# A change to a kernel

A Trainium2 kernel in Tile. Each change is traced through the code before it is run; then its result is given, and at the end why.

## The inputs

From the reference program:

~~~python
D_MODEL = 1024
BATCH = 1
SEQ = 512
DEPTH = 1
DEC_BATCH = 1
DEC_SEQ = 1024
PAST_LEN = 128
D_MIX = D_MODEL
D_ATTN = D_MIX // 2
D_POOL = D_MIX - D_ATTN
HEAD_DIM = 64
N_HEADS = D_ATTN // HEAD_DIM
N_KV_HEADS = 2
GROUP = N_HEADS // N_KV_HEADS
D_Q = N_HEADS * HEAD_DIM
D_KV = N_KV_HEADS * HEAD_DIM
POOL_WINDOWS = (2, 4, 8, 16)
N_POOL_GROUPS = len(POOL_WINDOWS)
POOL_GROUP_DIM = D_POOL // N_POOL_GROUPS
D_IN = D_Q + 2 * D_KV + D_POOL
D_FF = 4 * D_MODEL
GRID_W = 64
ROPE_THETA = 10000.0
Q_BLOCK = 128
EPS = 1e-6
N_MOD = 6
kernel_name = "hymba_attn_pool_encoder"
_first_inputs = setup_inputs
_drawn_inputs = setup_inputs
def setup_inputs(seed: int = 0) -> dict:
    key = jax.random.key(seed)
    ks = jax.random.split(key, 20)
    f32 = jnp.float32
    def nrm(k, shape, scale):
        return jax.random.normal(k, shape, f32) * scale
    def gain(k, shape):
        return 1.0 + 0.02 * jax.random.normal(k, shape, f32)
    return {
        "x_prompt": nrm(ks[0], (BATCH, SEQ, D_MODEL), 1.0),
        "x_sample": nrm(ks[1], (DEC_BATCH, DEC_SEQ, D_MODEL), 1.0),
        "c_prompt": nrm(ks[2], (BATCH, D_MODEL), 1.0),
        "c_sample": nrm(ks[3], (DEC_BATCH, D_MODEL), 1.0),
        "w_ada": nrm(ks[4], (DEPTH, D_MODEL, N_MOD * D_MODEL), 0.5 * D_MODEL ** -0.5),
        "b_ada": nrm(ks[5], (DEPTH, N_MOD * D_MODEL), 0.01),
        "g_pre_mix": gain(ks[6], (DEPTH, D_MODEL)),
        "g_post_mix": gain(ks[7], (DEPTH, D_MODEL)),
        "g_pre_mlp": gain(ks[8], (DEPTH, D_MODEL)),
        "g_post_mlp": gain(ks[9], (DEPTH, D_MODEL)),
        "w_in": nrm(ks[10], (DEPTH, D_MODEL, D_IN), D_MODEL ** -0.5),
        "g_q": gain(ks[11], (DEPTH, HEAD_DIM)),
        "g_k": gain(ks[12], (DEPTH, HEAD_DIM)),
        "w_pool": nrm(ks[13], (DEPTH, N_POOL_GROUPS, POOL_GROUP_DIM, POOL_GROUP_DIM), POOL_GROUP_DIM ** -0.5),
        "pool_scale": gain(ks[14], (DEPTH, D_POOL)),
        "w_out": nrm(ks[15], (DEPTH, D_MIX, D_MODEL), D_MIX ** -0.5),
        "w_ff1": nrm(ks[16], (DEPTH, D_MODEL, D_FF), D_MODEL ** -0.5),
        "w_ff2": nrm(ks[17], (DEPTH, D_FF, D_MODEL), D_FF ** -0.5),
    }
def setup_inputs(seed=0):
    import zlib
    import numpy as np
    out = dict(_first_inputs(seed))
    spreads = {}
    factors = {'b_ada': 3.901,
     'g_pre_mix': 8.0,
     'g_post_mix': 23.143,
     'g_pre_mlp': 98.729,
     'g_post_mlp': 105.773,
     'g_q': 118.64,
     'g_k': 121.396,
     'pool_scale': 68.161}
    for name, (base, spread) in spreads.items():
        noise = np.random.default_rng([zlib.crc32(name.encode()), seed]).standard_normal(out[name].shape)
        drawn = base * np.exp(spread * noise) if base else spread * noise
        out[name] = __import__('jax').numpy.asarray(drawn.astype(out[name].dtype))
    for name, factor in factors.items():
        out[name] = (out[name] * factor).astype(out[name].dtype)
    return out
def setup_inputs(seed=0):
    import zlib
    import numpy as np
    out = dict(_drawn_inputs(seed))
    spreads = {}
    factors = {'g_pre_mlp': 2.675, 'g_post_mlp': 2.771, 'g_q': 8.0, 'g_k': 8.0}
    for name, (base, spread) in spreads.items():
        noise = np.random.default_rng([zlib.crc32(name.encode()), seed]).standard_normal(out[name].shape)
        drawn = base * np.exp(spread * noise) if base else spread * noise
        out[name] = __import__('jax').numpy.asarray(drawn.astype(out[name].dtype))
    for name, factor in factors.items():
        out[name] = (out[name] * factor).astype(out[name].dtype)
    return out
~~~

## The kernel

This version passes the check below. Parts that the changes do not touch are left out, as marked.

~~~python
from contextlib import ExitStack
import concourse.bass as bass
import concourse.tile as tile
from concourse import mybir
from concourse._compat import with_exitstack
F32 = mybir.dt.float32
F32R = mybir.dt.float32r
I32 = mybir.dt.int32
BF16 = mybir.dt.bfloat16
AF = mybir.ActivationFunctionType
AL = mybir.AluOpType
AX = mybir.AxisListType
PSUM = bass.MemoryType.PSUM
KB = 8
NFB = 32
# ... lines 16 to 19 left out
def weave(fg, bgs):
    credit = [0.0] * len(bgs)
    for _ in fg:
        for i, (bg, rate) in enumerate(bgs):
            credit[i] += rate
            while credit[i] >= 1.0:
                credit[i] -= 1.0
                next(bg, None)
def drain(g):
    for _ in g:
        pass
def chain(*gs):
    for g in gs:
        yield from g
@with_exitstack
def hymba_encoder_layer(ctx, tc, xp, xs, ns_, vec, gqk, rope, edge, ident_in, w_ada_c,
# ... lines 36 to 41 left out
    def open_pool(name, bufs=1, **kw):
        g = tc.tile_pool(name=name, bufs=bufs, reuse_waits="tile", **kw)
        p = g.__enter__()
        return p, (lambda: g.__exit__(None, None, None))
    def open_each(prefix, n, **kw):
        ps = [open_pool(f"{prefix}{i}", **kw) for i in range(n)]
        def close():
            for _, c in reversed(ps):
                c()
        return [p for p, _ in ps], close
    const = ctx.enter_context(tc.tile_pool(name="const", bufs=1))
    rpool = ctx.enter_context(tc.tile_pool(name="rpool", bufs=2))
    st_p = ctx.enter_context(tc.tile_pool(name="stats", bufs=2))
    dram = ctx.enter_context(tc.tile_pool(name="dram", bufs=1, space=bass.MemoryType.DRAM))
# ... lines 56 to 64 left out
    f_d = dram.tile([7, 14, 128, 512], F32, name="f_d")
    fl_d = dram.tile([2, 4, 128, 512], F32, name="fl_d")
    s1_d = dram.tile([16, 128, 512], F32, name="s1_d")
    x1_d = {c: dram.tile([8, 128, T[c]], F32, name=f"x1_d{c}") for c in (0, 1)}
    dma = nc.sync.dma_start
    put = nc.scalar.dma_start
# ... lines 71 to 76 left out
    mod = const.tile([128, 48, 2], F32, name="mod")
    a_mix = const.tile([128, KB, 2], F32, name="a_mix")
    a_mlp = const.tile([128, KB, 2], F32, name="a_mlp")
# ... lines 80 to 91 left out
    def load_raw(src, n=1024):
        r = rpool.tile([128, 1024], F32, tag="raw", name="raw")
        dma(r[:, :n], src)
        return r
    wp_ = [None]
    def load_w(src, n=1024, dst=None):
        r = load_raw(src, n)
        if dst is None:
            fh, fl = (wp_[0].tile([128, 1024], F32R, tag=t, name=t)[:, :n] for t in ("wh", "wl"))
# ... lines 101 to 112 left out
    def mm_tile():
        return ps_mm.tile([128, 512], F32, tag="mm", name="mm")
    def block(ps, wh, wl, acts, ks=range(KB)):
# ... lines 116 to 125 left out
        for _ in range(3):
# ... lines 127 to 153 left out
        for i, sq in enumerate(sqs):
            square_sums(m, sq, i == 0, i == len(sqs) - 1)
        return norm_sums(m)
    def sumsq_add(ss, src, m, eng):
        sq = ss if m == 0 else st_p.tile([128, 512], F32, tag="sq", name="sq")[:, :src.shape[-1]]
        nc.scalar.activation(out=sq, in_=src, func=AF.Square)
        if 0 < m < KB - 1:
            eng.tensor_tensor(ss, ss, sq, AL.add)
        return sq
    def modulate(xt, R, a, sh, hh, hl, pin=False, eng=None):
        (eng or nc.vector).tensor_tensor(xt, xt, R, AL.mult)
        ins = nc.scalar.activation(out=xt, in_=xt, func=AF.Identity, bias=sh, scale=a)
# ... lines 166 to 169 left out
    def gemv_part(c, jb, r, cb, out):
        return nc.vector.tensor_tensor_reduce(out=out, in0=r, in1=cb, op0=AL.mult, op1=AL.add,
                                              scale=1.0, scalar=0.0, accum_out=mod[:, jb, c:c + 1])
# ... lines 173 to 187 left out
    def gemv_cols(c, cb, lo=16, hi=48, pool=None):
        late = []
# ... lines 190 to 207 left out
        for hf in range(2):
# ... lines 209 to 218 left out
    pq, pq_close = open_pool("pq", side="right")
    pd, pd_close = open_pool("pd", side="right")
    pc, pc_close = open_each("pc", 3, side="right")
    pa, pa_close = open_pool("pa")
# ... lines 223 to 262 left out
    def raw_tile():
        return rpool.tile([128, 1024], F32, tag="raw", name="raw")
    def make_h(c, hf, pool):
# ... lines 266 to 276 left out
        for k in range(KB):
# ... lines 278 to 284 left out
            modulate(x2[:, k % 2], R, a_mix[:, k, c:c + 1], mod[:, k, c:c + 1], hh, hl,
                     eng=nc.gpsimd if hf and k > 3 else nc.vector)
            h_t[c, hf, k] = (hh, hl)
            yield
    def evac(ps, t=None):
        t = st_p.tile([128, 512], F32, tag="ss", name="xT") if t is None else t
# ... lines 291 to 297 left out
    def qk_post(c, hf, xT, blk):
# ... lines 299 to 302 left out
        sq = st_p.tile([128, 512], F32, tag="sq", name="sqh")
# ... lines 304 to 316 left out
        t2 = tmp("t2", "t2")
# ... lines 318 to 351 left out
    def u_load(g, f, u):
        lo, hi = (8, 528) if f == 0 else (0, 520)
# ... lines 354 to 356 left out
    def u_post(c, g, buf=None):
        w = 2 << g
        hw = w // 2
        for f in range(NH[c]):
# ... lines 361 to 375 left out
            mx = u[:, 8:520]
# ... lines 377 to 387 left out
            po = st_p.tile([128, 512], F32, tag="sq", name="po")
# ... lines 389 to 392 left out
    def in_proj_p():
# ... lines 394 to 399 left out
        ss = st_p.tile([128, 512], F32, tag="ss", name="ss")
# ... lines 401 to 404 left out
        for k in range(KB):
            if k == 0:
                nc.scalar.activation(out=ss, in_=hp[k], func=AF.Square)
            else:
                sq = st_p.tile([128, 512], F32, tag="sq", name="sq")
# ... lines 410 to 412 left out
        late = []
# ... lines 414 to 418 left out
        for k in range(KB):
            g = []
            for jb in (k, 8 + k):
# ... lines 422 to 424 left out
                ins = gemv_part(0, jb, r, cb0, junk)
# ... lines 426 to 469 left out
    def in_proj_s():
        pend = []
        ws = {}
        for blk, hf in [(b, f) for f in range(2) for b in S_IN[:3]] + [(b, f) for b in S_IN[3:] for f in range(2)]:
            if hf == 0:
                ws[blk] = next_w()
            wh, wl = ws[blk]
# ... lines 477 to 491 left out
    def attention(c, pool):
# ... lines 493 to 497 left out
        def qk(u, h):
# ... lines 499 to 519 left out
            mx = st_p.tile([128, 1], F32, tag="amx", name="amx", bufs=3)
            den = st_p.tile([128, 1], F32, tag="aden", name="aden", bufs=3)
            nc.vector.tensor_reduce(mx, s[:, :n], AX.X, AL.max, negate=True)
            pr = pool.tile([128, n], F32, tag="p", name="p", bufs=3)
            nc.scalar.activation(out=pr, in_=s[:, :n], func=AF.Exp, bias=mx, accum_out=den)
            nc.vector.reciprocal(den, den)
            if h == 0:
                nc.scalar.activation(out=pr, in_=pr, func=AF.Copy, scale=den)
            else:
                nc.vector.tensor_scalar(pr, pr, den, None, op0=AL.mult)
            state[u][h] = pr
        def tr(u, h, f):
# ... lines 532 to 535 left out
            hi = state[u]["ph"][:, 4 * f:4 * f + 4, h, :]
            lo = state[u]["pl"][:, 4 * f:4 * f + 4, h, :]
            nc.scalar.activation(out=hi, in_=t, func=AF.Copy)
            nc.vector.tensor_tensor(lo, t, hi.bitcast(F32), AL.subtract)
        def pv(u):
            qb, j = units[u]
            kv = j // 2
            st = state.pop(u)
# ... lines 544 to 550 left out
            ao = pool.tile([128, 2, 128], F32, tag="ao", name="ao", bufs=2)
            nc.scalar.activation(out=ao, in_=x, func=AF.Copy)
            put(a_d[c][j].rearrange("h p d t -> (p d) h t")[:, :, qb * 128:(qb + 1) * 128], ao)
        nu = len(units)
        for i in range(2 * nu + 3):
# ... lines 556 to 562 left out
            if i >= 3 and i % 2 == 1:
                yield from pv((i - 3) // 2)
    ss_t = {}
    acc = {}
    hb = {}
    ring = [[], 0]
    land_ = [None, 0]
    def land():
        return land_[0].tile([128, 512], F32, tag="x", name="x", bufs=land_[1])
    def pair():
        pools, n = ring
        ring[1] += 1
        n %= sum(b for _, b in pools)
        for i, (pool, b) in enumerate(pools):
            if n < b:
                return tuple(pool.tile([128, 512], F32R, tag=f"f{t}{i}", name=f"f{t}", bufs=b) for t in "hl")
# ... lines 579 to 581 left out
    def out_proj(c, hf):
        sl = slice(hf * 512, (hf + 1) * 512)
        acts = {}
        for k in (4, 5, 6, 7, 0, 1, 2, 3):
            if k < 4:
                if k < 2:
                    r, r2 = acc[c, hf][2 * k:2 * k + 2]
                else:
                    t = raw_tile()
                    r, r2 = t[:, 0:512], t[:, 512:1024]
                for p, z in enumerate((r, r2)):
                    for h in range(2):
                        dma(z[h * 64:h * 64 + 64], a_d[c][k, h, p, :, sl])
                nc.gpsimd.tensor_tensor(r, r, r2, AL.add)
            else:
                r = acc[c, hf][k]
                dma(r, p_d[c][k - 4, :, sl])
            hh, hl = pair()
            nc.scalar.activation(out=hh, in_=r, func=AF.Copy)
            nc.vector.tensor_tensor(hl, r, hh.bitcast(F32), AL.subtract)
            acts[k] = (hh, hl)
        yield
        ss = st_p.tile([128, 512], F32, tag="ss", name="ss")
        for m in range(KB):
            wh, wl = next_w()
# ... lines 607 to 613 stand in the diff
        R = norm_vec(ss_t[c, hf])
        yield
        sqs = []
        if c == 0:
            sums = sums_tile()
        else:
            ss = st_p.tile([128, 512], F32, tag="ss", name="ss2")
        for m in range(KB):
            mx = acc[c, hf][m]
            xt = land()
            dma(xt, X[c][m, :, sl])
            nc.vector.scalar_tensor_tensor(mx, mx, gg_mix[:, m, c:c + 1], R, op0=AL.mult, op1=AL.mult)
            (nc.gpsimd if c == 0 and m in (3, 5, 7) else nc.vector).tensor_tensor(mx, mx, xt, AL.add)
            put(x1_d[c][m, :, sl], mx)
            if c == 0:
                nc.scalar.activation(out=xt, in_=mx, func=AF.Square)
                sqs.append(xt)
# ... lines 631 to 637 stand in the diff
                square_sums(sums, sqs[m], False, m == KB - 1)
            R2 = norm_sums(sums)
        else:
            R2 = norm_vec([ss, sq])
        yield
        if c == 1 and hf == 1:
            yield from combine_h(R2)
            return
        for m, (hh, hl) in enumerate(hi_lo(c, hf)):
            modulate(acc[c, hf][m], R2, a_mlp[:, m, c:c + 1], mod[:, 24 + m, c:c + 1], hh, hl)
            yield
    def ffn_ops(groups):
        ops = []
        g0 = done = 0
        for gi, G in enumerate(groups):
            first, last = gi == 0, gi == len(groups) - 1
            while done < min(g0 + G + 1, NFB):
                ops.append(((w_ff1[done],), done, None))
                done += 1
            for m in range(KB):
                ops.append(((w_ff2[m, :, g0:g0 + G, :], G * 128), None, (m, g0, G, first, last)))
            g0 += G
        return ops
    def sumsq_last(c, hf, m, t0, n, fin):
        a = acc[c, hf][m][:, t0:t0 + n]
        if m == 0 and t0 == 0:
            ss_t[c, hf] = st_p.tile([128, 512], F32, tag="ss", name="ssf")
        ss = ss_t[c, hf][:, t0:t0 + n]
        sq = sumsq_add(ss, a, m, nc.vector)
        if m == KB - 1:
            fin((c, hf, [ss, sq], t0, n))
    def ffn(c, ops, fin):
        f_t = {}
        for w, fb, cols in ops:
            wh, wl = next_w()
            ps = mm_tile()
            if fb is not None:
                yield from block(ps, wh, wl, hi_lo(c, 0))
                r = land()
                fh, fl = pair()
                nc.scalar.activation(out=r, in_=ps, func=AF.Relu)
                nc.scalar.activation(out=fh, in_=r, func=AF.Square)
                nc.gpsimd.tensor_tensor(r, r, r, AL.mult)
                nc.vector.tensor_tensor(fl, r, fh.bitcast(F32), AL.subtract)
                f_t[fb] = (fh, fl)
                continue
            m, g0, G, first, last = cols
            a = acc[c, 0][m]
            yield from block(ps, wh, wl, [f_t[g0 + i] for i in range(G)], range(G))
            if first:
                nc.scalar.activation(out=a, in_=ps, func=AF.Copy)
            else:
                nc.vector.tensor_tensor(a, a, ps, AL.add)
# ... lines 691 to 700 stand in the diff
        return stage_[0].tile([128, 512], F32, tag="x", name="x", bufs=12)
    def prod(ps, w, b, start=True):
        wh, wl = w
        n = len(b)
        for k, (bh, bl) in enumerate(b):
            for i, (x, y) in enumerate(((wh, bh), (wh, bl), (wl, bh))):
                nc.tensor.matmul(ps, lhsT=x[:, k, :], rhs=y, start=start and k == i == 0,
# ... lines 708 to 792 stand in the diff
            ps = [P1, P2] if early else ([] if late else [P1, P2]) + [P5, P6, P3, P7, P4]
            order += [(i, p, early, late) for p in ps]
# ... lines 795 to 829 stand in the diff
                if early:
                    dma(s1_d[i], s[1])
            if p == P2:
                c11 = stage()
# ... lines 834 to 867 stand in the diff
                    nc.vector.tensor_tensor(c21, ps, s.pop(("l", i)), AL.add)
                    square(c21, c21)
# ... lines 870 to 1020 stand in the diff
        steps = range(0, KB, g)
        xts = {}
        def load(m):
            xts[m] = land()
            dma(xts[m].rearrange("p (m t) -> p m t", m=g), x1_d[c][m:m + g, :, sl].rearrange("m p t -> p m t"))
        for m in steps[:lands]:
            load(m)
        R = norm_vec(sqs)
        yield
        for m in steps:
            if m not in xts:
                load(m)
            for i in range(g):
                a = acc[c, hf][m + i][:, t0:t0 + n]
                xt = xts[m][:, i * n:i * n + n]
                out = a if g == 1 else xt
                gg = gg_mlp[:, m + i, c:c + 1]
                if (m + i) % (2 if g == 1 else 3) == 1:
                    nc.scalar.activation(out=a, in_=a, func=AF.Copy, scale=gg)
                    nc.gpsimd.tensor_tensor(a, a, R, AL.mult)
                    nc.gpsimd.tensor_tensor(out, a, xt, AL.add)
                else:
                    nc.vector.scalar_tensor_tensor(a, a, gg, R, op0=AL.mult, op1=AL.mult)
                    nc.vector.tensor_tensor(out, a, xt, AL.add)
                yield
                yield
            dma(Y[c][m:m + g, :, sl].rearrange("m p t -> p m t"),
                (a if g == 1 else xts[m]).rearrange("p (m t) -> p m t", m=g))
    posts = []
    rest = []
    def run_posts():
        while posts:
            for _ in posts.pop(0):
                yield
    cb1 = pa.tile([128, 1024], F32, name="cb1")
    ip = in_proj_p()
    for _ in range(20):
        next(ip)
    setup_rest()
    weave(ip, [(chain(pre_norm(0), pre_norm(1)), 0.32)])
    for z in (pb_close, pa_close, pc_close, pd_close):
        z()
    wpool = ctx.enter_context(tc.tile_pool(name="wpool", bufs=3, reuse_waits="tile"))
    wp_[0] = wpool
    hs, hs_close = open_each("hs", 2 * KB)
    hs0, hs1 = hs[8:14] + hs[0:2], hs[2:8] + hs[14:16]
    w_seq += [(w_in[b],) for b in S_IN]
    w_seq += [(w_out[m],) for m in range(KB)]
    p_ops = ffn_ops([7, 7, 6, 6, 6])
    w_seq += [op[0] for op in p_ops]
    w_seq += [(w_out[m],) for _ in range(2) for m in range(KB)]
    def first_w(n):
        for _ in range(n):
            w_ready.append(load_w(*w_seq.pop(0)))
            yield
    weave(chain(first_w(1), make_h(1, 0, hs0), first_w(2)), [(rest[0], 0.5)])
    drain(rest[0])
    pq_close()
    drain(make_h(1, 1, hs1))
    att0, att0_close = open_pool("att0", side="right")
    bg = attention(0, att0)
    gv = gemv_cols(0, cb0, 16, 40, inp)
    gv = chain([0] * 5, gv)
    bg = chain([0] * 6, bg)
    weave(in_proj_s(), [(bg, 1.2), (gv, 0.28)])
    drain(bg)
    drain(gv)
    att0_close()
    attp_close()
# ... lines 1090 to 1096 stand in the diff
    ea, ea_close = open_each("ea", KB)
    eb, eb_close = open_each("eb", 4)
    hb[0, 0] = hb[1, 0] = hb_tiles(ea, "hA")
    acc[0, 0] = acc[1, 1] = acc_tiles(eb, "accA")
    f0, f0_close = open_pool("f0")
    ring[:] = [(f0, 8)], 0
    land_[:] = f0, 4
    att1, att1_close = open_pool("att1", side="right")
    bg = attention(1, att1)
    cb = f0.tile([128, 1056], F32, name="cb")
    weave(out_proj(0, 0), [(bg, 0.5)])
    def gemv_rest():
        make_cb(0, cb[:, 0:1024])
        yield from gemv_cols(0, cb[:, 0:1024], 40)
        make_cb(1, cb[:, 0:1024])
        yield from gemv_cols(1, cb[:, 0:1024])
        for g in range(4):
            yield from u_post(1, g, (cb[:, 0:528], cb[:, 528:1056]))
    gv = gemv_rest()
    fin = []
    weave(out_post(0, 0), [(bg, 1.4)])
    weave(ffn(0, p_ops, fin.append), [(bg, 1.0), (gv, 0.35)])
    drain(bg)
    drain(gv)
    att1_close()
    attc_close()
# ... lines 1123 to 1129 stand in the diff
    acc[1, 0] = acc_tiles(ed, "accB")
    ring[:] = [(fa, 12)], 0
    stage_[0] = f1
    land_[:] = f1, 12
    weave(out_proj(1, 0), [(finish(*fin.pop()), 0.7)])
    weave(out_proj(1, 1), [(out_post(1, 0), 0.6)])
    fa_close()
    et, et_close = open_each("et", 16, side="right")
    hop[P1], hop[P2] = hb[1, 0][:4], hb[1, 0][4:]
    for n, p in enumerate((P5, P6, P3, P7)):
# ... lines 1140 to 1169 stand in the diff
def _layout(i):
    import numpy as np
    def a(name):
        return np.asarray(i[name])
    def cols(v):
        return v.reshape(-1, 128).T
    def xt(v):
        return v[0].T.reshape(8, 128, -1)
    def stat(w):
        k, m = w.shape
        return w.reshape(k // 128, 128, m // 128, 128).transpose(2, 1, 0, 3)
    w_ada = a("w_ada")[0]
    w_in = a("w_in")[0]
    rows = (np.arange(1024) // 64).astype(np.float32)
    colp = (np.arange(1024) % 64).astype(np.float32)
    inv = (np.float32(1.0) / (np.float32(10000.0) ** (np.arange(16, dtype=np.float32) / np.float32(16)))).astype(np.float32)
# ... lines 1186 to 1194 left out
    out = {
# ... lines 1196 to 1206 left out
        "w_out": stat(a("w_out")[0]), "w_ff1": stat(a("w_ff1")[0]), "w_ff2": stat(a("w_ff2")[0]),
    }
    return {k: np.ascontiguousarray(v) for k, v in out.items()}
def kernel(**inputs):
    import numpy as np
    import concourse.bacc as bacc
    from concourse.bass_utils import run_bass_kernel_spmd
# ... lines 1214 to 1216 left out
    for n in _ORDER:
        feed[f"in_{n}"] = arrs[n]
        args.append(nc.dram_tensor(f"in_{n}", arrs[n].shape, mybir.dt.from_np(arrs[n].dtype), kind="ExternalInput").ap())
    for n, t in (("yp", 512), ("ys", 1024)):
        args.append(nc.dram_tensor(f"out_{n}", (8, 128, t), F32, kind="ExternalOutput").ap())
# ... lines 1222 to 1225 left out
    return tuple(np.ascontiguousarray(res[f"out_{n}"].reshape(1024, t).T[None])
                 for n, t in (("yp", 512), ("ys", 1024)))
~~~

## The check

Each version is built for the chip and then run in the instruction-level simulator with its race detector on. The run must end, and the outputs must be finite and agree with the reference within bounds. A version can fail by a data race, a semaphore race, a deadlock, NaN or inf, wrong values, a read of memory that it has not written, or a refusal by the build. The simulator fills memory that was never written with NaN and refuses most reads of bytes that still belong to an earlier tile. Tile gives a tile its slot at its first write; tiles of one tag take their slots in the order in which the code first writes them, while other ready work may be reordered; a deadlock over slots is found when the kernel is built. The race detector takes semaphore waits and drains, with what follows from them, as order. Queue order serves between TensorE's matmuls and transposes, except in the row-tile case below; on another engine it does not order a compute instruction's write after an earlier compute instruction's read, whatever the distance. It also counts as data races, when nothing orders them, two engines on one PSUM bank and 32-partition quadrant, reads included; two matmuls from different row tiles of one tiling mode into one bank and quadrant; and two Pool instructions in which different Q7 cores both read or both write the same 16 partitions, the cores being counted from each operand's start partition. A wait on an engine's compute instruction covers its earlier compute instructions. Most reads of SBUF or PSUM bytes last written under another tensor's name are refused, padding included.

## Change 1, to the kernel above

~~~diff
--- before.py
+++ after.py
@@ -607,7 +607,7 @@
             ps = mm_tile()
             yield from block(ps, wh, wl, acts, ks=(4, 5, 6, 7, 0, 1, 2, 3))
             nc.scalar.activation(out=acc[c, hf][m], in_=ps, func=AF.Copy)
-            sq = sumsq_add(ss, acc[c, hf][m], m, nc.gpsimd)
+            sq = sumsq_add(ss, acc[c, hf][m], m, nc.vector if c else nc.gpsimd)
         ss_t[c, hf] = ss, sq
     def out_post(c, hf):
         sl = slice(hf * 512, (hf + 1) * 512)
@@ -631,7 +631,7 @@
                 if m > 1:
                     square_sums(sums, sqs[m - 2], m == 2, False)
             else:
-                sq = sumsq_add(ss, mx, m, nc.gpsimd)
+                sq = sumsq_add(ss, mx, m, nc.vector)
             yield
         if c == 0:
             for m in (KB - 2, KB - 1):
@@ -691,10 +691,10 @@
             if last:
                 sumsq_last(c, 0, m, 0, 512, fin)
     P1, P2, P5, P6, P3, P7, P4 = range(7)
-    SGROUPS = ((0, 4), (8, 4), (16, 3), (22, 3))
+    SGROUPS = ((0, 5), (10, 5), (20, 4))
     LAST0 = 28
     PAIRS = [(g0 + i, g0 + G + i) for g0, G in SGROUPS for i in range(G)] + [(28, 30), (29, 31)]
-    NE = 6
+    NE = 12
     hop = {}
     stage_ = [None]
     def stage():
@@ -708,85 +708,94 @@
                                  stop=k == n - 1 and i == 2, skip_group_check=not start)
             if k % 2 or k == n - 1:
                 yield
-    def split(hi, lo, x, eng=None):
+    def split(hi, lo, x):
         nc.scalar.activation(out=hi, in_=x, func=AF.Copy)
-        (eng or nc.vector).tensor_tensor(lo, x, hi.bitcast(F32), AL.subtract)
+        nc.vector.tensor_tensor(lo, x, hi.bitcast(F32), AL.subtract)
+    made = set()
     def combine_h(R2):
         a0, a1 = acc[1, 0], acc[1, 1]
+        def put_op(p, k, x):
+            t = hop[p][k]
+            split(t[:, 0], t[:, 1], x)
+        for k in range(5):
+            if k < 4:
+                for m in (k, k + 4):
+                    nc.vector.tensor_tensor(a1[m], a1[m], R2, AL.mult)
+                    ins = nc.scalar.activation(out=a1[m], in_=a1[m], func=AF.Identity, bias=mod[:, 24 + m, 1:2],
+                                               scale=a_mlp[:, m, 1:2])
+                    tc.keep_in_program_order(ins)
+            if k:
+                nc.vector.tensor_tensor(a0[k - 1], a1[k - 1], a0[k - 1], AL.subtract)
+                put_op(P5, k - 1, a0[k - 1])
+            yield
+        made.add(P5)
         for k in range(4):
-            for m in (k, k + 4):
-                nc.vector.tensor_tensor(a1[m], a1[m], R2, AL.mult)
-                ins = nc.scalar.activation(out=a1[m], in_=a1[m], func=AF.Identity, bias=mod[:, 24 + m, 1:2],
-                                           scale=a_mlp[:, m, 1:2])
-                tc.keep_in_program_order(ins)
-            b11, b21, b12, b22 = a0[k], a0[k + 4], a1[k], a1[k + 4]
+            t2 = stage()
+            nc.vector.tensor_tensor(t2, a1[k + 4], a0[k], AL.subtract)
+            put_op(P6, k, t2)
+            nc.vector.tensor_tensor(a0[k + 4], a0[k + 4], t2, AL.subtract)
             yield
-            def put_op(p, x, eng=None):
-                t = hop[p][k]
-                split(t[:, 0], t[:, 1], x, eng)
-            nc.vector.tensor_tensor(b11, b12, b11, AL.subtract)
-            t2 = stage()
-            put_op(P5, b11)
-            nc.vector.tensor_tensor(t2, b22, b11, AL.subtract)
+        made.add(P6)
+        for k in range(4):
+            put_op(P3, k, a1[k + 4])
+            if k % 2:
+                yield
+        made.add(P3)
+        for k in range(4):
+            nc.vector.tensor_tensor(a1[k], a1[k + 4], a1[k], AL.subtract)
+            put_op(P7, k, a1[k])
             yield
-            put_op(P6, t2)
-            nc.gpsimd.tensor_tensor(b12, b22, b12, AL.subtract)
-            put_op(P3, b22)
+        made.add(P7)
+        for k in range(4):
+            hop[P4].append(eb[k].tile([128, 2, 512], F32R, tag="a", name="hT"))
+            put_op(P4, k, a0[k + 4])
             yield
-            nc.gpsimd.tensor_tensor(b21, b21, t2, AL.subtract)
-            put_op(P7, b12)
-            yield
-            hop[P4].append(eb[k].tile([128, 2, 512], F32R, tag="a", name="hT"))
-            put_op(P4, b21)
-            yield
+        made.add(P4)
     def hops(p):
         return [(t[:, 0], t[:, 1]) for t in hop[p]]
-    wt = []
-    def w_half(n=512):
-        if not wt:
-            wt.extend(wp_[0].tile([128, 1024], F32R, tag=t, name=t) for t in ("wh", "wl"))
-            return tuple(t[:, :n] for t in wt)
-        h = tuple(t[:, 512:512 + n] for t in wt)
-        wt.clear()
-        return h
-    def w_whole(x):
-        wt.clear()
-        h, l = (wp_[0].tile([128, 1024], F32R, tag=t, name=t) for t in ("wh", "wl"))
+    def w_pair(x, n=1024):
+        h, l = (wp_[0].tile([128, 1024], F32R, tag=t, name=t)[:, :n] for t in ("wh", "wl"))
         split(h, l, x)
-        return [tuple(f[:, i * 512:(i + 1) * 512].rearrange("p (k m) -> p k m", m=128) for f in (h, l))
-                for i in range(2)]
-    def ff1_weights(fa, fb, early, late):
-        ra = load_raw(w_ff1[fa])
-        if not late:
-            p1, p2 = w_whole(ra)
-            yield P1, p1
-            yield P2, p2
-        if early:
-            return
-        rb = load_raw(w_ff1[fb])
-        a11, a12, a21, a22 = ra[:, 0:512], ra[:, 512:1024], rb[:, 0:512], rb[:, 512:1024]
-        s12 = s_tile()
-        s43 = s_tile()
-        nc.gpsimd.tensor_tensor(s12[:, 0:512], a21, a22, AL.add)
-        nc.gpsimd.tensor_tensor(s12[:, 512:1024], s12[:, 0:512], a11, AL.subtract)
-        p5, p6 = w_whole(s12)
-        yield P5, p5
-        yield P6, p6
-        nc.gpsimd.tensor_tensor(s43[:, 0:512], a12, s12[:, 512:1024], AL.subtract)
-        nc.gpsimd.tensor_tensor(s43[:, 512:1024], a11, a21, AL.subtract)
-        p3, p7 = w_whole(s43)
-        yield P3, p3
-        yield P7, p7
-        h, l = (wp_[0].tile([128, 1024], F32R, tag=t, name=t)[:, :512] for t in ("wh", "wl"))
-        split(h, l, a22)
-        yield P4, tuple(f.rearrange("p (k m) -> p k m", m=128) for f in (h, l))
-    n_s = [0]
-    def s_tile():
-        n_s[0] += 1
-        return ed[n_s[0] % 4].tile([128, 1024], F32, tag="a", name="sw")
-    def ff1_s(both):
+        return tuple(f.rearrange("p (k m) -> p k m", m=128) for f in (h, l))
+    def w_two(x):
+        w = w_pair(x)
+        return [tuple(f[:, 4 * i:4 * i + 4] for f in w) for i in range(2)]
+    def ff1_s(need, ahead):
         seq = [(e, True, False) for e in range(NE)] + [(i, False, i < NE) for i in range(len(PAIRS))]
-        gens = [(i, ff1_weights(*PAIRS[i], early, late)) for i, early, late in seq]
+        n_raw = [0]
+        def raw(i, q, early):
+            if early:
+                t = raw_tile()
+            else:
+                r = n_raw[0] % 6
+                n_raw[0] += 1
+                t = raw_tile() if r < 2 else ed[r - 2].tile([128, 1024], F32, tag="a", name="rawx")
+            dma(t, w_ff1[PAIRS[i][q]])
+            return t
+        raws = []
+        def load_raws(upto):
+            while len(raws) <= min(upto, len(seq) - 1):
+                i, early, late = seq[len(raws)]
+                raws.append([raw(i, q, early) for q in range(1 if early else 2)])
+        def weights(n):
+            i, early, late = seq[n]
+            load_raws(n + 1)
+            ra = raws[n][0]
+            if not late:
+                yield from zip((P1, P2), w_two(ra))
+            if early:
+                return
+            rb = raws[n][1]
+            a11, a12, a21, a22 = ra[:, 0:512], ra[:, 512:1024], rb[:, 0:512], rb[:, 512:1024]
+            s1 = stage()
+            nc.vector.tensor_tensor(s1, a21, a22, AL.add)
+            yield P5, w_pair(s1, 512)
+            nc.vector.tensor_tensor(a21, a11, a21, AL.subtract)
+            nc.vector.tensor_tensor(a11, s1, a11, AL.subtract)
+            nc.vector.tensor_tensor(a12, a12, a11, AL.subtract)
+            yield from zip((P6, P3), w_two(ra))
+            yield from zip((P7, P4), w_two(rb))
+        gens = [(e[0], weights(n)) for n, e in enumerate(seq)]
         ready = {}
         order = []
         for i, early, late in seq:
@@ -795,35 +804,41 @@
         for n in range(len(order) - 1):
             if order[n][1] == P4 and order[n + 1][1] in (P1, P5):
                 order[n], order[n + 1] = order[n + 1], order[n]
-        made = [0]
+        count = [0]
         def prepare(upto):
-            while gens and made[0] < upto:
+            while gens and count[0] < upto:
                 i, g = gens[0]
                 got = next(g, None)
                 if got is None:
                     gens.pop(0)
                     continue
                 ready[i, got[0]] = got[1]
-                made[0] += 1
+                count[0] += 1
         bank = {}
         s = {}
         f = {}
         def square(x, src):
             nc.scalar.activation(out=x, in_=src, func=AF.Relu)
-            nc.vector.tensor_tensor(x, x, x, AL.mult)
+            nc.scalar.activation(out=x, in_=x, func=AF.Square)
         for n, (i, p, early, late) in enumerate(order):
-            if n == 2 * NE:
-                both()
+            if n >= 2 * NE:
+                need(p)
+            if n == len(order) - 2:
+                ahead()
             prepare(n + 4)
             w = ready.pop((i, p))
-            if p in (P1, P6):
-                if p == P1 or late:
-                    bank[i, "a"] = ps_f.tile([128, 512], F32, tag="a", name="pa", bufs=3)
+            if p == P1 or (p == P6 and late):
+                bank[i, "a"] = ps_f.tile([128, 512], F32, tag="a", name="pa", bufs=3)
             if p == P5:
                 bank[i, "c"] = ps_f.tile([128, 512], F32, tag="c", name="pc", bufs=2)
+                if late:
+                    s["l", i] = stage()
+                    dma(s["l", i], s1_d[i])
+            if p == P7 and late:
+                f[i, 0] = stage()
+                dma(f[i, 0], f_d[P1, i])
             ps = mm_tile() if p == P2 else bank[i, "c" if p in (P5, P3) else "a"]
-            first = p in (P1, P2, P5) or (p == P6 and late)
-            yield from prod(ps, w, hops(p), first)
+            yield from prod(ps, w, hops(p), p in (P1, P2, P5) or (p == P6 and late))
             if p == P1:
                 s[1] = stage()
                 nc.scalar.activation(out=s[1], in_=ps, func=AF.Copy)
@@ -834,34 +849,19 @@
                 nc.vector.tensor_tensor(c11, ps, s[1], AL.add)
                 square(c11, c11)
                 f[i, 0] = c11
-                if early:
-                    dma(f_dst(i, P1), c11)
-            if p == P5:
-                s[5] = stage()
+                if i < 14:
+                    dma(f_d[P1, i], c11)
+            if p in (P5, P6):
+                s[p] = stage()
                 if late:
-                    s["l", i] = stage()
-                    dma(s["l", i], s1_d[i])
-                    nc.vector.tensor_tensor(s[5], ps, s["l", i], AL.add)
+                    nc.vector.tensor_tensor(s[p], ps, s["l", i], AL.add)
                 else:
-                    nc.scalar.activation(out=s[5], in_=ps, func=AF.Copy)
-            if p == P6:
-                s[2] = stage()
-                if late:
-                    nc.vector.tensor_tensor(s[2], ps, s["l", i], AL.add)
-                else:
-                    nc.scalar.activation(out=s[2], in_=ps, func=AF.Copy)
-            if p == P3:
-                if late:
-                    pass
-                c12 = stage()
-                nc.vector.tensor_tensor(c12, ps, s[2], AL.add)
-                square(c12, c12)
-                f[i, 1] = c12
-            if p == P7:
-                c22 = stage()
-                nc.vector.tensor_tensor(c22, ps, s[5], AL.add)
-                square(c22, c22)
-                f[i, 3] = c22
+                    nc.scalar.activation(out=s[p], in_=ps, func=AF.Copy)
+            if p in (P3, P7):
+                c = stage()
+                nc.vector.tensor_tensor(c, ps, s[P6 if p == P3 else P5], AL.add)
+                square(c, c)
+                f[i, 1 if p == P3 else 3] = c
             if p == P4:
                 c21 = stage()
                 if late:
@@ -870,151 +870,144 @@
                 else:
                     square(c21, ps)
                 f[i, 2] = c21
-                ff2_factors(i, late, *(f.pop((i, q), None) for q in range(4)))
-    def f_dst(i, p):
-        return f_d[p, i]
-    def ff2_factors(i, late, f11, f12, f21, f22):
-        if i >= 14:
-            for q, x in enumerate((f11, f12, f21, f22)):
-                dma(fl_d[i - 14, q], x)
-            return
-        if late:
-            f11 = stage()
-            dma(f11, f_d[P1, i])
-        else:
-            dma(f_d[P1, i], f11)
+            if i >= 14:
+                for q, x in enumerate(f.pop((i, q), None) for q in range(4)):
+                    if x is not None:
+                        put(fl_d[i - 14, q], x)
+            elif p == P4:
+                ff2_factors(i, *(f.pop((i, q)) for q in range(4)))
+    def ff2_factors(i, f11, f12, f21, f22):
         dma(f_d[P2, i], f21)
         dma(f_d[P3, i], f22)
         t1, t2, t4 = stage(), stage(), stage()
-        nc.gpsimd.tensor_tensor(t1, f12, f11, AL.subtract)
+        nc.vector.tensor_tensor(t1, f12, f11, AL.subtract)
         dma(f_d[P5, i], t1)
-        nc.gpsimd.tensor_tensor(f12, f22, f12, AL.subtract)
+        nc.vector.tensor_tensor(f12, f22, f12, AL.subtract)
         dma(f_d[P7, i], f12)
-        nc.gpsimd.tensor_tensor(t2, f22, t1, AL.subtract)
+        nc.vector.tensor_tensor(t2, f22, t1, AL.subtract)
         dma(f_d[P6, i], t2)
-        nc.gpsimd.tensor_tensor(t4, f21, t2, AL.subtract)
+        nc.vector.tensor_tensor(t4, f21, t2, AL.subtract)
         dma(f_d[P4, i], t4)
-    def ff2_s(pools, fin):
-        fop, wra, wrb, wrx, accp = pools
-        Q = {(p, j): accp[p * 4 + j].tile([128, 512], F32, name=f"q{p}_{j}") for p in range(7) for j in range(4)}
-        ra, rb, rx, fo = {}, {}, {}, {}
+    f_ring = []
+    f_n = [0]
+    def f_tile():
+        f_n[0] += 1
+        return f_ring[(f_n[0] - 1) % len(f_ring)].tile([128, 2, 512], F32R, tag="a", name="fo")
+    def ff2_s(pools):
         steps = [(g, p, j) for g in range(len(SGROUPS)) for p in range(7) for j in range(4)]
         base = [sum(G for _, G in SGROUPS[:g]) for g in range(len(SGROUPS))]
+        blocks = [(g, p, i) for g in range(len(SGROUPS)) for p in range(7) for i in range(SGROUPS[g][1])]
+        owner = [7 * g + p for g, p, i in blocks] + [7 * len(SGROUPS)] * 8
+        last = [(i, hf) for hf in range(2) for i in range(2)]
+        fo, ra, rb, rx, wk = {}, {}, {}, {}, {}
+        ready = {}
+        todo = list(steps)
+        loaded = [0]
+        def load_f(q):
+            n = loaded[0]
+            if n >= len(owner) or (n + 1 >= 12 and owner[n + 1 - 12] >= q):
+                return False
+            loaded[0] += 2
+            r = raw_tile()
+            if n < len(blocks):
+                for h in range(2):
+                    g, p, i = blocks[n + h]
+                    dma(r[:, h * 512:h * 512 + 512], f_d[p, base[g] + i])
+                keys = [(g, p) for g, p, i in blocks[n:n + 2]]
+            else:
+                i, hf = last[(n - len(blocks)) // 2]
+                dma(r.rearrange("p (i t) -> p i t", i=2), fl_d[i, hf::2].rearrange("i p t -> p i t"))
+                keys = [(hf, i + 2 * q) for q in range(2)]
+            for h in range(2):
+                t = f_tile()
+                split(t[:, 0], t[:, 1], r[:, h * 512:h * 512 + 512])
+                fo.setdefault(keys[h], []).append((t[:, 0], t[:, 1]))
+            return True
         def load_a(g, j, which):
             if g == len(SGROUPS):
                 return
             g0, G = SGROUPS[g]
-            m, pool, d = (2 * j, wra, ra) if which == "a" else (2 * j + 1, wrb, rb)
-            t = pool[j].tile([128, 1024], F32, name=f"wr{which}{j}")[:, :2 * G * 128]
+            m, pool, d = (2 * j, pools["wra"], ra) if which == "a" else (2 * j + 1, pools["wrb"], rb)
+            t = pool[j].tile([128, 1280], F32, tag="a", name=f"wr{which}{j}")[:, :2 * G * 128]
             dma(t.rearrange("p (k m) -> p k m", m=128), w_ff2[m, :, g0:g0 + 2 * G, :])
             d[g, j] = t
-        def quads(g, j):
+        def sums(g, j):
             n = SGROUPS[g][1] * 128
-            return ra[g, j][:, :n], ra[g, j][:, n:], rb[g, j][:, :n], rb[g, j][:, n:]
-        def sums(g, j):
-            a11, a12, a21, a22 = quads(g, j)
-            n = SGROUPS[g][1] * 128
-            s1 = wrx[j].tile([128, 512], F32, name=f"wx{j}")[:, :n]
+            a11, a12, a21, a22 = ra[g, j][:, :n], ra[g, j][:, n:], rb[g, j][:, :n], rb[g, j][:, n:]
+            s1 = pools["wrx"][j].tile([128, 640], F32, tag="a", name=f"wx{j}")[:, :n]
             rx[g, j] = s1
-            nc.gpsimd.tensor_tensor(s1, a21, a22, AL.add)
-            nc.gpsimd.tensor_tensor(a21, a11, a21, AL.subtract)
-            nc.gpsimd.tensor_tensor(a11, s1, a11, AL.subtract)
-            nc.gpsimd.tensor_tensor(a12, a12, a11, AL.subtract)
-        ready = {}
-        todo = list(steps)
-        def prepare(n):
-            while todo and len(ready) < n:
+            nc.vector.tensor_tensor(s1, a21, a22, AL.add)
+            nc.vector.tensor_tensor(a21, a11, a21, AL.subtract)
+            nc.vector.tensor_tensor(a11, s1, a11, AL.subtract)
+            nc.vector.tensor_tensor(a12, a12, a11, AL.subtract)
+        def prepare(upto):
+            while todo and len(ready) < upto:
                 g, p, j = todo.pop(0)
-                n_ = SGROUPS[g][1] * 128
-                src = rx[g, j] if p == P5 else (rb if p in (P7, P4) else ra)[g, j]
-                src = src if p == P5 else src[:, n_:] if p in (P2, P3, P4) else src[:, :n_]
-                h, l = w_half(n_)
-                split(h, l, src)
-                ready[g, p, j] = tuple(f.rearrange("p (k m) -> p k m", m=128) for f in (h, l))
-        fseq = [(g, p, i) for g in range(len(SGROUPS)) for p in range(7) for i in range(0, SGROUPS[g][1], 2)]
-        def load_f():
-            if not fseq:
-                return
-            g, p, i = fseq.pop(0)
-            n = min(2, SGROUPS[g][1] - i)
-            r = raw_tile()[:, :n * 512]
-            b = base[g] + i
-            dma(r.rearrange("p (i t) -> p i t", i=n), f_d[p, b:b + n].rearrange("i p t -> p i t"))
-            t = fop.tile([128, 2, 1024], F32R, tag="f", name="fo", bufs=6)
-            split(t[:, 0, :n * 512], t[:, 1, :n * 512], r)
-            fo.setdefault((g, p), []).extend((t[:, 0, q * 512:(q + 1) * 512], t[:, 1, q * 512:(q + 1) * 512])
-                                             for q in range(n))
+                g0, G = SGROUPS[g]
+                n = G * 128
+                if g == 0 and p in (P1, P2):
+                    src = raw_tile()[:, :n]
+                    k0 = g0 if p == P1 else g0 + G
+                    dma(src.rearrange("p (k m) -> p k m", m=128), w_ff2[2 * j, :, k0:k0 + G, :])
+                else:
+                    src = rx[g, j] if p == P5 else (rb if p in (P7, P4) else ra)[g, j]
+                    src = src if p == P5 else src[:, n:] if p in (P2, P3, P4) else src[:, :n]
+                ready[g, p, j] = w_pair(src, n)
+        def load_k(m, pool):
+            r = load_raw(w_ff2[m, :, LAST0:NFB, :], 512)[:, :512]
+            t = pool.tile([128, 2, 512], F32R, name=f"wk{m}")
+            split(t[:, 0], t[:, 1], r)
+            wk[m] = tuple(t[:, q].rearrange("p (k m) -> p k m", m=128) for q in range(2))
+        load_f(1)
+        prepare(1)
+        load_f(1)
+        prepare(2)
+        load_f(1)
+        yield
+        Q = [[pools["accp"].tile([128, 512], F32, name=f"q{m}_{j}") for j in range(4)] for m in range(4)]
+        c11, c12, c21, c22 = Q
         for j in range(4):
             load_a(0, j, "a")
-        load_f()
-        load_f()
-        for j in range(4):
             load_a(0, j, "b")
-        for n, (g, p, j) in enumerate(steps):
+        chain_ = {}
+        for g, p, j in steps:
+            q = 7 * g + p
+            lastg = g == len(SGROUPS) - 1
             if p == P2:
                 sums(g, j)
             if p == P7:
                 load_a(g + 1, j, "a")
             if p == P1 and g:
                 load_a(g, j, "b")
-            prepare(4)
-            if j in (0, 2):
-                load_f()
-            ps = mm_tile() if n % 3 == 0 else ps_f.tile([128, 512], F32, tag="a", name="pq", bufs=3)
-            yield from prod(ps, ready.pop((g, p, j)), fo[g, p])
-            q = Q[p, j]
-            if g == 0:
-                nc.scalar.activation(out=q, in_=ps, func=AF.Copy)
-            else:
-                nc.vector.tensor_tensor(q, q, ps, AL.add)
-            if g == len(SGROUPS) - 1:
-                yield from combine(p, j, Q)
+            if lastg and p == P4 and j:
+                load_k(j - 1, pools["kp0"])
+            prepare(3)
+            load_f(q)
+            if p == P1:
+                chain_[j] = ps_g.tile([128, 512], F32, tag=f"a{j}", name="pa")
+            chained = p in (P1, P6, P7, P4)
+            ps = chain_[j] if chained else mm_tile()
+            yield from prod(ps, ready.pop((g, p, j)), fo[g, p], p == P1 or not chained)
+            for c in {P1: (c11,), P2: (c11,), P5: (c12, c22), P6: (c12,), P3: (c12,), P7: (c22,), P4: (c21,)}[p]:
+                if g == 0 and p in (P1, P5, P4):
+                    nc.scalar.activation(out=c[j], in_=ps, func=AF.Copy)
+                else:
+                    nc.vector.tensor_tensor(c[j], c[j], ps, AL.add)
         for j in range(4):
-            acc[1, 0][2 * j], acc[1, 0][2 * j + 1] = Q[P2, j], Q[P4, j]
-            acc[1, 1][2 * j], acc[1, 1][2 * j + 1] = Q[P3, j], Q[P5, j]
-    def combine(p, j, Q):
-        def add(o, a, b):
-            nc.gpsimd.tensor_tensor(Q[o, j], Q[a, j], Q[b, j], AL.add)
-        if p == P2:
-            add(P2, P1, P2)
-        if p == P6:
-            add(P6, P1, P6)
-            add(P1, P6, P5)
-        if p == P3:
-            add(P3, P1, P3)
-        if p == P7:
-            add(P7, P6, P7)
-            add(P5, P7, P5)
-        if p == P4:
-            add(P4, P7, P4)
-        yield
-    def ff2_last(fop, kp, fin):
-        fo = {}
-        for i in range(2):
-            for hf in range(2):
-                r = raw_tile()
-                dma(r.rearrange("p (i t) -> p i t", i=2), fl_d[i, hf::2].rearrange("i p t -> p i t"))
-                t = fop.tile([128, 2, 1024], F32R, tag="f", name="fo", bufs=6)
-                split(t[:, 0], t[:, 1], r)
-                for q in range(2):
-                    fo[hf, i + 2 * q] = (t[:, 0, q * 512:(q + 1) * 512], t[:, 1, q * 512:(q + 1) * 512])
-        wk = {}
-        def load_k(m):
-            r = load_raw(w_ff2[m, :, LAST0:NFB, :], 512)[:, :512]
-            t = kp.tile([128, 2, 512], F32R, name=f"wk{m}")
-            split(t[:, 0], t[:, 1], r)
-            wk[m] = tuple(t[:, q].rearrange("p (k m) -> p k m", m=128) for q in range(2))
-        load_k(0)
-        load_k(1)
+            acc[1, 0][2 * j], acc[1, 0][2 * j + 1] = c11[j], c21[j]
+            acc[1, 1][2 * j], acc[1, 1][2 * j + 1] = c12[j], c22[j]
+        pools["close"]()
+        while load_f(q + 1):
+            pass
         for hf, t0, n in ((0, 0, 512), (1, 0, 256), (1, 256, 256)):
             for m in range(KB):
-                if hf == 0 and m + 2 < KB:
-                    load_k(m + 2)
+                if hf == 0 and 3 <= m + 2 < KB:
+                    load_k(m + 2, pools["kp"])
                 ps = mm_tile()[:, :n]
-                yield from prod(ps, wk[m], [tuple(x[:, t0:t0 + n] for x in fo[hf, k]) for k in range(4)])
+                yield from prod(ps, wk[m], [tuple(x[:, t0:t0 + n] for x in fo[hf, k][0]) for k in range(4)])
                 a = acc[1, hf][m][:, t0:t0 + n]
                 nc.vector.tensor_tensor(a, a, ps, AL.add)
-                sumsq_last(1, hf, m, t0, n, fin)
+                sumsq_last(1, hf, m, t0, n, pools["fin"])
     def finish(c, hf, sqs, t0=0, n=512, lands=4):
         sl = slice(hf * 512 + t0, hf * 512 + t0 + n)
         g = 512 // n
@@ -1090,7 +1083,7 @@
     inp_close()
     hs_close()
     def hb_tiles(pools, name):
-        return [p.tile([128, 2, 512], F32R, name=f"{name}{i}") for i, p in enumerate(pools)]
+        return [p.tile([128, 2, 512], F32R, tag="a", name=f"{name}{i}") for i, p in enumerate(pools)]
     def acc_tiles(pools, name):
         ts = [p.tile([128, 2, 512], F32, tag="a", name=f"{name}{i}") for i, p in enumerate(pools)]
         return [ts[m % 4][:, m // 4] for m in range(KB)]
@@ -1123,7 +1116,7 @@
     f0_close()
     for z in (ps_x_close, ps_t_close, ps_s_close):
         z()
-    ps_f = ctx.enter_context(tc.tile_pool(name="ps_f", bufs=1, space=PSUM, reuse_waits="tile"))
+    ps_f, ps_f_close = open_pool("ps_f", space=PSUM)
     ed, ed_close = open_each("ed", 4)
     f1, f1_close = open_pool("f1")
     fa, fa_close = open_pool("fa", side="right")
@@ -1140,30 +1133,46 @@
         hop[p] = [et[4 * n + k].tile([128, 2, 512], F32R, name=f"h{p}_{k}") for k in range(4)]
     hop[P4] = []
     op = out_post(1, 1)
-    weave(ff1_s(lambda: drain(op)), [(op, 1.25)])
+    def need(p):
+        while p not in made and p not in (P1, P2):
+            next(op)
+        if p == P4:
+            drain(op)
+    f_ring += ea
+    pools = {}
+    f2_ = ff2_s(pools)
+    def ahead():
+        next(f2_)
+    weave(ff1_s(need, ahead), [(op, 0.8)])
     et_close()
-    for z in (f1_close, ed_close, eb_close, ea_close):
+    ps_f_close()
+    for z in (f1_close, ed_close, eb_close):
         z()
-    fop, fop_close = open_pool("fop")
+    ps_g = ctx.enter_context(tc.tile_pool(name="ps_g", bufs=1, space=PSUM, reuse_waits="tile"))
+    fx, fx_close = open_each("fx", 4, side="right")
+    f_ring += fx
+    accp, accp_close = open_pool("accp", side="right")
+    kp0, kp0_close = open_pool("kp0")
+    wrx, wrx_close = open_each("wrx", 4)
     wra, wra_close = open_each("wra", 4)
     wrb, wrb_close = open_each("wrb", 4)
-    wrx, wrx_close = open_each("wrx", 4)
-    accp, accp_close = open_each("accp", 28, side="right")
-    drain(ff2_s((fop, wra, wrb, wrx, accp), None))
-    for z in (wrx_close, wrb_close, wra_close):
-        z()
-    kp, kp_close = open_pool("kp")
-    f2, f2_close = open_pool("f2")
-    land_[:] = f2, 8
+    last_close = []
     fin = []
-    def finished(a):
-        fin.append(finish(*a, lands=8))
-    for _ in chain(ff2_last(fop, kp, finished), [0]):
+    def close_w():
+        for z in (wrb_close, wra_close, wrx_close):
+            z()
+        pools["kp"], c = open_pool("kp")
+        f2, c2 = open_pool("f2")
+        last_close.extend((c2, c))
+        land_[:] = f2, 8
+    pools.update(accp=accp, kp0=kp0, wrx=wrx, wra=wra, wrb=wrb, close=close_w,
+                 fin=lambda a: fin.append(finish(*a, lands=8)))
+    for _ in chain(f2_, [0]):
         if fin and next(fin[0], 1) == 1:
             fin.pop(0)
     for f in fin:
         drain(f)
-    for z in (f2_close, kp_close, fop_close, accp_close):
+    for z in last_close + [kp0_close, ea_close, accp_close, fx_close]:
         z()
 _ORDER = ["xp", "xs", "ns_", "vec", "gqk", "rope", "edge", "ident", "w_ada_c", "w_in_k", "w_in", "w_pool",
           "w_out", "w_ff1", "w_ff2"]
~~~

### Trace

**Step 1. Hunks in order.**
- `out_proj` and `out_post`: the sum-of-squares adds for c=1 move from Pool to DVE. `ss` and `sq` are unchanged.
- `SGROUPS` becomes (0,5), (10,5), (20,4), and `NE` goes from 6 to 12.
- `split` loses `eng`. `combine_h` is regrouped by product and gains the set `made`.
- `w_half` and `w_whole` become `w_pair` and `w_two` (tags wh/wl, three buffers each).
- `ff1_s` takes `need` and `ahead`, and holds its raws in `rpool` and `ed`.
- The evacuations in `ff1_s` are merged. `ff2_factors` moves to DVE, and the i>=14 stores go to the scalar queue.
- `ff2_s` is rewritten: `f_ring` (8 tiles in `ea`, later 4 in `fx`), one dict `fo`, PSUM chains in `ps_g`, and `ff2_last` merged in.
- `hb_tiles` gains tag "a". `ps_f` becomes closable. Pools are opened and closed in a new order.

**Step 2. Groups.** 5+5+4 = 14 pairs and 2·14 = 28 = `LAST0`; `f_d` has 14 entries per product. The widest weight is 2·5·128 = 1280 columns, matching `tile([128, 1280]...)`. The half of 640 fits in `w_pair`'s 1024.

**Step 3. `combine_h` algebra.** P5 = a1[k]-a0[k]. P6 is `t2` = a1[k+4]-P5. P4 is a0[k+4]-t2, P3 is a1[k+4], and P7 is a1[k+4]-a1[k]. These are the removed formulas. Tile hT goes into `eb[k]` only in the P4 loop, after the last reads of a1[k] and a1[k+4] in the P7 loop. That closes it.

**Step 4. Does a raw take `ed` while a0 is still read?** `ed` holds a0. Raw index 2 first selects `ed[0]`, for seq[13], loaded by `load_raws(n + 1)` when weights(12) starts. The early generators give 24 items, so `prepare(n + 4)` reaches weights(12) at n=21. By then 21 products of two yields give 42·0.8 = 33 steps of `op`. `out_post(1,1)` yields 1+8+1 times and `combine_h` 5+4+2+4+4 = 19, so it ends on step 30. All a0 reads precede the new tiles in the code.

**Step 5. Three raws in two slots?** weights(11) first loads two `raw_tile()`s for seq[12] while raw 11 has not been split. The second one's DMA waits for that split, which depends only on wh/wl slots and on the raw itself. Other ready work may pass, so no cycle forms here.

**Step 6. `weights` algebra.** s1 = a21+a22 (P5), a11' = s1-a11 (P6), a12' = a12-a11' (P3), a21' = a11-a21 (P7), and a22 (P4). `w_two(ra)` and `w_two(rb)` slice k 0..3 and 4..7 accordingly. The key `s[1]` does not meet P5=2 or P6=3.

**Step 7. Stage slots.** Around a late P4 the live ones are l, f0, c12, c22, l', s5', c21, t1, t2, t4, and possibly one s1. That is 11 of 12.

**Step 8. i>=14 stores.** The pops run after every product, so each of the four values is stored once, to `fl_d[i - 14, q]`. For i<14, `f_d[P1, i]` is written at P2, before a late reload.

**Step 9. `ahead`.** It runs at len(order)-2, which is P7 of i=15. P1 and P2 of i=15, the last readers of the `ea` tiles hA, come earlier. Six `f_tile`s take ea[0..5], and two weight pairs plus the P7/P4 pair fill three slots. Later tiles take ea[6], ea[7], fx[0..3], then ea[0] again for the thirteenth.

**Step 10. Space and banks.** Old ff2 phase: 28·2 + 6·8 + 4·4·2 + 4·2 = 144 KiB. New: `accp` 32, `ea`+`fx` 48, `wra`+`wrb` 40, `wrx` 10, `kp0` 12, making 142 KiB. `ps_g` takes four banks where `ps_f` took five. After `close_w`, 50 KiB give way to `kp` 20 and `f2` 16.

**Step 11. Ring order in `load_f`.** There are 98 blocks plus 8 last ones. A load goes ahead only if `owner[n+1-12] < q`, so the readers registered by the steps up to that point belong to finished products. For products alone, ring reuse is sound.

**Step 12. What do the final products read?** `fo` is one dict. Product blocks enter it under `keys = [(g, p) for g, p, i in blocks[n:n + 2]]`, and the tail blocks under `keys = [(hf, i + 2 * q) for q in range(2)]`. Both go through `fo.setdefault(keys[h], []).append(...)`. Is the product entry removed? The step reads `prod(ps, ready.pop((g, p, j)), fo[g, p], ...)`: only `ready` is popped. Nothing in the printed `ff2_s` deletes from `fo`.

First trip: n=0 puts (g=0, p=P1=0) blocks 0 and 1 in fo[0,0]. After group 0 it has five entries, the first being `f_tile` number 0 in ea[0]. Tail trip n=98: i=0, hf=0 gives keys (0,0) and (0,2), appended as sixth entries. The last loop takes `fo[hf, k][0]`, which is entry 0, so fo[0,0][0] is tile 0 of `f_d[P1, 0]` rather than `fl_d`. For hf=1, keys (1,0..3) meet group 1's P1, P2, P5, P6 lists likewise. All eight lookups collide.

**Step 13. Consequence.** Tile 0's accessors now include the tail matmuls, so its release waits for them. `f_tile` number 12 is again ea[0], tag "a", one slot, and its first write (`split`) needs that release. Block 12 is (g=0, P5, i=2), read by a P5 product through `mm_tile()`. The tail matmul writes a later `mm_tile()` of the same tag, whose first write must follow the P5 product's. So tile 12's write waits on the tail matmul, the tail matmul on the P5 product, and the P5 product on tile 12. The cycle is independent of timing.

**Step 14. Could it surface as something else?** Had a slot been handed over despite the pending read, the stale handle would be a read of another tile's bytes, and otherwise wrong operands. Release depends on all accessors, so the slot is never handed over and the cycle comes first, at build.

**Step 15. Weighing.** Steps 2 to 11 close. The key collision of step 12 is certain on every schedule. The forecast is a deadlock over the slot of ea[0] (and its fellows in the ring), found when the kernel is built. A stale-tile read is the second possibility.

Verdict before the run: it deadlocks (chance of passing: 4 in 100).

### Result

The version deadlocked.

~~~text
DeadlockException: Deadlock detected!
Tile wrb3_13188 (needed by I-13189, InstDMACopy from kernel.py::932) is waiting for a slot of tag 'a' of pool 'wrb3' (bufs=1); all of that tag's slots are held by wrb3_12317.
Tile wra0_12888 (needed by I-12889, InstDMACopy from kernel.py::932) is waiting for a slot of tag 'a' of pool 'wra0' (bufs=1); all of that tag's slots are held by wra0_12303.
Tile wra1_12919 (needed by I-12920, InstDMACopy from kernel.py::932) is waiting for a slot of tag 'a' of pool 'wra1' (bufs=1); all of that tag's slots are held by wra1_12307.
Tile wra2_12950 (needed by I-12951, InstDMACopy from kernel.py::932) is waiting for a slot of tag 'a' of pool 'wra2' (bufs=1); all of that tag's slots are held by wra2_12311.
Tile wra3_12972 (needed by I-12973, InstDMACopy from kernel.py::932) is waiting for a slot of tag 'a' of pool 'wra3' (bufs=1); all of that tag's slots are held by wra3_12315.
Tile wrb0_13101 (needed by I-13102, InstDMACopy from kernel.py::932) is waiting for a slot of tag 'a' of pool 'wrb0' (bufs=1); all of that tag's slots are held by wrb0_12305.
Tile wrb1_13133 (needed by I-13134, InstDMACopy from kernel.py::932) is waiting for a slot of tag 'a' of pool 'wrb1' (bufs=1); all of that tag's slots are held by wrb1_12309.
Tile wrb2_13165 (needed by I-13166, InstDMACopy from kernel.py::932) is waiting for a slot of tag 'a' of pool 'wrb2' (bufs=1); all of that tag's slots are held by wrb2_12313.
Tile fo_12452 (needed by I-12453, InstActivation from kernel.py::712) is waiting for a slot of tag 'a' of pool 'ea0' (bufs=1); all of that tag's slots are held by fo_12135.
Tile wh_12595 (needed by I-12597, InstActivation from kernel.py::712) is waiting for a slot of tag 'wh' (without tag= or offset=, a tile's tag is its name) of pool 'wpool' (bufs=3); all of that tag's slots are held by wh_12517, wh_12543, wh_12564.
[cut]
~~~

## Trying a fix

Steps 12 and 13 found it: fo_12452 is the tile waiting for pool 'ea0', and fo_12135 is its holder, pinned by the tail's `fo[hf, k][0]`. The wra, wrb and wh waits likely follow; the list is cut. Tail operands need their own keys at both store and lookup.

~~~diff
--- before.py
+++ after.py
@@ -918,5 +918,5 @@
                 i, hf = last[(n - len(blocks)) // 2]
                 dma(r.rearrange("p (i t) -> p i t", i=2), fl_d[i, hf::2].rearrange("i p t -> p i t"))
-                keys = [(hf, i + 2 * q) for q in range(2)]
+                keys = [("last", hf, i + 2 * q) for q in range(2)]
             for h in range(2):
                 t = f_tile()
@@ -1005,5 +1005,5 @@
                     load_k(m + 2, pools["kp"])
                 ps = mm_tile()[:, :n]
-                yield from prod(ps, wk[m], [tuple(x[:, t0:t0 + n] for x in fo[hf, k][0]) for k in range(4)])
+                yield from prod(ps, wk[m], [tuple(x[:, t0:t0 + n] for x in fo["last", hf, k][0]) for k in range(4)])
                 a = acc[1, hf][m][:, t0:t0 + n]
                 nc.vector.tensor_tensor(a, a, ps, AL.add)
~~~

Each tail key now holds one entry, read from `fl_d`, so `ea0` is released after its product. The 98 product blocks and 8 tail blocks fit the ring of 12, and each load waits only on finished products. No space or tile is added. The remaining risk is a fault that the build never reached, such as a race or wrong values in the PSUM chains or the pool handover; the recounted algebra and slices hold, so a pass is likely. Chance of passing: 85 in 100.

The patched version passed the check.

The pass confirms that separate tail keys are enough: the build ends and the values, tail included, stay within bounds; the patched version was not run on a chip. The patch cures the fault and adds no order. It gives up nothing of the change, and no second place needed mending. One phrase is too strong: "each load waits only on finished products". A load also waits for a `raw` slot and for its `f_d` or `fl_d` stores.

## Why change 1 failed

The rule comes from the code and the message: a slot is freed only after every recorded reader, so one late lookup of an old list entry holds a ring tile past the point where the ring needs it again. Before the change `ff2_last` had its own `fo = {}`, so the product keys and the tail keys could not meet.

On a chip. The build stops while the instructions are being ordered, so no program exists and nothing reaches a chip.

The trace in hindsight. The forecast was right, and step 12 decided it: only `ready` is popped, and the tail takes the oldest entry. Recounted, these hold: 7·14 = 98 blocks, 8+4 = 12 ring tiles, index 12 is P5 i=2, and 142 against 144 KiB. Step 5 rests on the stated rule that other ready work may be reordered. The patched version leaves `load_raws` as it was and passes, which bears that step out. Step 13 holds whatever the unprinted buffer count of `mm_tile()` is: the eight PSUM banks leave it at most four beside `ps_g`, the four P5 products of group 0 all read tile 12, and each keeps its PSUM tile until it has done so. The order of first writes alone would not close the cycle, since a P5 product first writes its PSUM tile with block 10. Step 15's alternative, a stale read, did not come first, and its source, the shared keys, is gone from the patched version.

To carry over. When two generators with separate dicts are merged into one, write out both key sets and check that they are disjoint. Any lookup by `[0]` on a shared list can hold an old ring tile past its reuse.
